# A change to a kernel

A Trainium2 kernel in Tile for eight cores. Each change is traced through the code before it is run; then its result is given, and at the end why.

## The inputs

From the reference program:

~~~python
D_MODEL = 1024
BATCH = 1
SEQ = 2048
DEPTH = 1
D_PLE = 256
A_HEADS = 4
A_DK = 128
A_DV = 128
A_WIDTH = A_HEADS * A_DK
B_HEADS = 8
B_DH = 64
B_WIDTH = B_HEADS * B_DH
D_MIX = A_WIDTH + B_WIDTH
IN_WIDTHS = (A_WIDTH, A_WIDTH, A_HEADS * A_DV, A_HEADS * A_DV,
             B_WIDTH, B_WIDTH, B_WIDTH, B_WIDTH)
D_IN = sum(IN_WIDTHS)
CHUNK = 64
Q_BLOCK = 128
EPS = 1e-6
kernel_name = "hymba_hgrn2_stickbreaking_trunk"
_first_inputs = setup_float32
_narrow_inputs = setup_float32
_drawn_inputs = setup_float32
def setup_float32(seed: int = 0) -> dict:
    key = jax.random.key(0)
    ks = jax.random.split(key, 14)
    f32 = jnp.float32
    nrm = lambda k, shape, s: jax.random.normal(k, shape, f32) * s
    return {
        "x": nrm(ks[0], (BATCH, SEQ, D_MODEL), 1.0),
        "p": nrm(ks[1], (DEPTH, BATCH, SEQ, D_PLE), 1.0),
        "norm_mix": 1.0 + nrm(ks[2], (DEPTH, D_MODEL), 0.02),
        "w_in": nrm(ks[3], (DEPTH, D_MODEL, D_IN), D_MODEL ** -0.5),
        "a_out_norm": 1.0 + nrm(ks[4], (DEPTH, A_HEADS * A_DV), 0.02),
        "b_out_norm": 1.0 + nrm(ks[5], (DEPTH, B_WIDTH), 0.02),
        "w_out": nrm(ks[6], (DEPTH, D_MIX, D_MODEL), 0.5 * D_MIX ** -0.5),
        "lb_logits": nrm(ks[7], (DEPTH, A_WIDTH), 0.1),
        "ple_gate_norm": 1.0 + nrm(ks[8], (DEPTH, D_MODEL), 0.02),
        "w_ple_gate": nrm(ks[9], (DEPTH, D_MODEL, D_MODEL), D_MODEL ** -0.5),
        "w_ple_proj": nrm(ks[10], (DEPTH, D_PLE, D_MODEL), D_PLE ** -0.5),
        "ple_post_norm": 1.0 + nrm(ks[11], (DEPTH, D_MODEL), 0.02),
        "final_norm": 1.0 + nrm(ks[12], (D_MODEL,), 0.02),
    }
def setup_float32(seed=0):
    import zlib
    import numpy as np
    out = dict(_first_inputs(seed))
    spreads = {}
    factors = {}
    for name, (base, spread) in spreads.items():
        noise = np.random.default_rng([zlib.crc32(name.encode()), seed]).standard_normal(out[name].shape)
        drawn = base * np.exp(spread * noise) if base else spread * noise
        out[name] = __import__('jax').numpy.asarray(drawn.astype(out[name].dtype))
    for name, factor in factors.items():
        out[name] = (out[name] * factor).astype(out[name].dtype)
    return out
def setup_float32(seed=0):
    out = dict(_narrow_inputs(seed))
    wider = {'norm_mix': 7.94,
     'a_out_norm': 12.0,
     'b_out_norm': 12.0,
     'ple_gate_norm': 12.0,
     'ple_post_norm': 6.91,
     'final_norm': 3.25}
    for name, times in wider.items():
        mean = out[name].mean()
        out[name] = (mean + times * (out[name] - mean)).astype(out[name].dtype)
    return out
def setup_float32(seed=0):
    import zlib
    import numpy as np
    out = dict(_drawn_inputs(seed))
    spreads = {}
    factors = {}
    for name, (base, spread) in spreads.items():
        noise = np.random.default_rng([zlib.crc32(name.encode()), seed]).standard_normal(out[name].shape)
        drawn = base * np.exp(spread * noise) if base else spread * noise
        out[name] = __import__('jax').numpy.asarray(drawn.astype(out[name].dtype))
    for name, factor in factors.items():
        out[name] = (out[name] * factor).astype(out[name].dtype)
    return out
def setup_inputs():
    return {k: jnp.asarray(v).astype(jnp.bfloat16) for k, v in setup_float32(0).items()}
~~~

## The kernel

This version passes the check below.

~~~python
import ml_dtypes
import numpy as np
import concourse.bass as bass
import concourse.tile as tile
from concourse import mybir
F32 = mybir.dt.float32
BF = mybir.dt.bfloat16
I32 = mybir.dt.int32
U8 = mybir.dt.uint8
ACT = mybir.ActivationFunctionType
ALU = mybir.AluOpType
AX = mybir.AxisListType
PSUM = bass.MemoryType.PSUM
RG = [list(range(8))]
EPS = 1e-6
def input_shard_spec():
    return {}
def _tables():
    p = np.arange(128)[:, None]
    ident = (p == np.arange(128)[None, :]).astype(np.float32)
    neg = np.where(np.arange(128)[None, :] >= p, -1e30, 0.0).astype(np.float32)
    masks = []
    for l in range(7):
        b = 1 << l
        m = np.arange(64 // b)[:, None] * (2 * b) + np.zeros((1, b), int)
        m = m.reshape(1, 64)
        masks.append(((p >= m) & (p < m + b)).astype(np.uint8))
    return np.concatenate([ident, neg], axis=1).astype(ml_dtypes.bfloat16), np.concatenate(masks, axis=1)
def kernel(tc, ins, outs):
    nc = tc.nc
    V, S, G, PE = nc.vector, nc.scalar, nc.gpsimd, nc.tensor
    pid = nc.partition_id()
    half = pid % 2
    head = pid // 2
    tab_np, mask_np = _tables()
    table = nc.inline_tensor(tab_np, name="ktab")
    mtable = nc.inline_tensor(mask_np, name="kmask")
    flags = nc.inline_tensor(
        np.repeat((np.arange(8) % 2).astype(np.float32)[:, None], 128, axis=1), name="kflag"
    )
    with (
        tc.tile_pool(name="cst", bufs=1) as cst,
        tc.tile_pool(name="bp", bufs=2) as bp,
        tc.tile_pool(name="sm", bufs=4) as sm,
        tc.tile_pool(name="pz", bufs=3, space=PSUM) as pz,
        tc.tile_pool(name="pt", bufs=2, space=PSUM) as ptp,
        tc.tile_pool(name="pm", bufs=2, space=PSUM) as pm,
        tc.tile_pool(name="po", bufs=1, space=PSUM) as po,
    ):
        early_cm = tc.tile_pool(name="early", bufs=1)
        early = early_cm.__enter__()
        wk = early
        xr = cst.tile([128, 2, 1024], BF, name="xr")
        nc.sync.dma_start(out=xr[:, 0, :], in_=ins["x"][0, bass.ds(pid * 128, 128), :])
        nc.sync.dma_start(out=xr[:, 1, :], in_=ins["x"][0, bass.ds(pid * 128 + 1024, 128), :])
        tabs = cst.tile([128, 256], BF, name="tabs")
        nc.scalar.dma_start(out=tabs[:], in_=table[:])
        ident = tabs[:, 0:128]
        negm = tabs[:, 128:256]
        gk = cst.tile([128, 24], BF, name="gk")
        nc.scalar.dma_start(out=gk[:, 16:24], in_=ins["norm_mix"][0, :].rearrange("(k p) -> p k", p=128))
        wB = early.tile([128, 8, 4, 64], BF, name="wB")
        for s in range(4):
            nc.sync.dma_start(
                out=wB[:, :, s, :],
                in_=ins["w_in"][0, :, bass.ds(pid * 64 + (2048 + 512 * s), 64)].rearrange("(k p) n -> p k n", p=128),
            )
        zero = cst.tile([128, 1], F32, name="zero")
        V.memset(zero[:], 0.0)
        def rsqrt(ssq, scale, n):
            m = sm.tile([128, n], F32, name="rs_m")
            V.tensor_scalar(out=m[:], in0=ssq, scalar1=0.5 * scale, scalar2=0.5 * EPS, op0=ALU.mult, op1=ALU.add)
            yi = sm.tile([128, n], I32, name="rs_y")
            V.tensor_scalar(out=yi[:], in0=m[:].bitcast(I32), scalar1=-0.5, scalar2=float(0x5EF759DF), op0=ALU.mult, op1=ALU.add)
            y = yi[:].bitcast(F32)
            t = sm.tile([128, n], F32, name="rs_t")
            for _ in range(2):
                if n == 1:
                    V.scalar_tensor_tensor(out=t[:], in0=y, scalar=y, in1=m[:], op0=ALU.mult, op1=ALU.mult)
                else:
                    V.tensor_tensor(out=t[:], in0=y, in1=y, op=ALU.mult)
                    V.tensor_tensor(out=t[:], in0=t[:], in1=m[:], op=ALU.mult)
                V.scalar_tensor_tensor(out=y, in0=t[:], scalar=-1.5, in1=y, op0=ALU.add, op1=ALU.mult)
            return yi
        uT = cst.tile([128, 2, 8, 8, 128], BF, name="uT")
        uTm = early.tile([128, 2, 8, 128], BF, name="uTm")
        junk = cst.tile([128, 1024], BF, name="junk")
        for hf in range(2):
            ssq = sm.tile([128, 1], F32, name="ssq")
            S.activation(junk[:], xr[:, hf, :], ACT.Square, accum_out=ssq[:])
            rs = rsqrt(ssq[:], 1.0 / 1024, 1)
            u = wk.tile([128, 1024], BF, name="u")
            V.tensor_scalar(out=u[:], in0=xr[:, hf, :], scalar1=rs[:].bitcast(F32), scalar2=None, op0=ALU.mult)
            pt = pm.tile([128, 8, 128], BF, name="ps")
            for k in range(8):
                PE.transpose(pt[:, k, :], u[:, k * 128:(k + 1) * 128], ident)
            V.tensor_tensor(out=uTm[:, hf], in0=pt[:], in1=gk[:, 16:24].unsqueeze(2).to_broadcast([128, 8, 128]), op=ALU.mult)
            with tc.collective(replica_groups=RG, shared_outs=[uT[:, hf]], sems=1, stream=f"u{hf}") as cc:
                (recv,) = cc.sems
                cc.remote_dma_broadcast_einops(uT[:, hf], uTm[:, hf], remote_sem=recv, repeat="R p k t -> S p R k t")
                cc.wait_inc(recv, 16, acquire=[uT[:, hf]])
        wA = early.tile([128, 8, 4, 128], BF, name="wA")
        for s in range(4):
            V.tensor_copy(wA[:, 0, s, 0:1], uTm[:, 1, 0, 0:1])
            nc.sync.dma_start(
                out=wA[:, :, s, :],
                in_=ins["w_in"][0, :, bass.ds(head * 128 + 512 * s, 128)].rearrange("(k p) n -> p k n", p=128),
            )
        flag = cst.tile([128, 1], F32, name="flag")
        nc.sync.dma_start(out=flag[:], in_=flags[bass.ds(pid, 1), :].rearrange("a p -> p a"))
        mask = cst.tile([128, 7, 64], U8, name="mask")
        nc.sync.dma_start(out=mask[:].rearrange("p a b -> p (a b)"), in_=mtable[:])
        nc.sync.dma_start(out=gk[:, 0:4], in_=ins["a_out_norm"][0, :].rearrange("(k p) -> p k", p=128))
        nc.sync.dma_start(out=gk[:, 4:8], in_=ins["b_out_norm"][0, :].rearrange("(k p) -> p k", p=128))
        nc.sync.dma_start(out=gk[:, 8:16], in_=ins["ple_gate_norm"][0, :].rearrange("(k p) -> p k", p=128))
        qT = cst.tile([64, 2048], BF, name="qT")
        kT = cst.tile([64, 2048], BF, name="kT")
        vB = cst.tile([128, 16, 64], BF, name="vB")
        gB = cst.tile([128, 16, 64], BF, name="gB")
        def proj_b(hf):
            for g in range(2):
                ps = pm.tile([128, 512], F32, name="ps")
                for k in range(8):
                    PE.matmul(
                        ps[:].rearrange("p (r t) -> p r t", r=4),
                        lhsT=wB[:, k, 0:2, :].rearrange("p a b -> p (a b)"),
                        rhs=uT[:, hf, 4 * g:4 * g + 4, k, :],
                        start=(k == 0), stop=(k == 7),
                    )
                c0 = hf * 1024 + g * 512
                V.tensor_copy(qT[:, c0:c0 + 512], ps[0:64, :])
                S.copy(kT[:, c0:c0 + 512], ps[64:128, :])
            for g in range(2):
                ps = pm.tile([128, 4, 2, 64], F32, name="ps")
                for r in range(4):
                    for k in range(8):
                        PE.matmul(
                            ps[:, r].rearrange("p a b -> p (a b)"),
                            lhsT=uT[:, hf, 4 * g + r, k, :],
                            rhs=wB[:, k, 2:4, :].rearrange("p a b -> p (a b)"),
                            start=(k == 0), stop=(k == 7),
                        )
                i0 = hf * 8 + g * 4
                V.tensor_copy(vB[:, i0:i0 + 4, :], ps[:, :, 0, :])
                sg = wk.tile([128, 4, 64], BF, name="sgB")
                S.activation(sg[:], ps[:, :, 1, :], ACT.Sigmoid)
                V.tensor_tensor(out=gB[:, i0:i0 + 4, :], in0=ps[:, :, 1, :], in1=sg[:], op=ALU.mult)
        def fold():
            for k in range(8):
                S.activation(wo[:, k, :], wo[:, k, :], ACT.Copy, scale=gkf[:, k:k + 1])
            for k in range(8):
                S.activation(wg[:, k, :], wg[:, k, :], ACT.Copy, scale=gkf[:, 8 + k:9 + k])
        pe = cst.tile([128, 2, 1024], BF, name="pe")
        def pe_rows():
            for hf in range(2):
                pt = pm.tile([128, 2, 128], BF, name="ps")
                for k in range(2):
                    PE.transpose(pt[:, k, :], pr[:, hf, k * 128:(k + 1) * 128], ident)
                pT = wk.tile([128, 2, 128], BF, name="pT")
                V.tensor_copy(pT[:], pt[:])
                pes = wk.tile([128, 1024], F32, name="pes")
                ssq = sm.tile([128, 2], F32, name="ssq2")
                for n in range(2):
                    sl = slice(n * 512, n * 512 + 512)
                    ps = pm.tile([128, 512], F32, name="ps")
                    for k in range(2):
                        PE.matmul(ps[:], lhsT=pT[:, k, :], rhs=wp[:, k, sl], start=(k == 0), stop=(k == 1))
                    S.copy(pes[:, sl], ps[:])
                    S.activation(junk[:, 0:512], pes[:, sl], ACT.Square, accum_out=ssq[:, n:n + 1])
                V.tensor_tensor(out=ssq[:, 0:1], in0=ssq[:, 0:1], in1=ssq[:, 1:2], op=ALU.add)
                rs = rsqrt(ssq[:, 0:1], 1.0 / 1024, 1)
                V.scalar_tensor_tensor(out=pe[:, hf, :], in0=pes[:], scalar=rs[:].bitcast(F32), in1=gpost[:], op0=ALU.mult, op1=ALU.mult)
        NC = 4
        Cb = [bp.tile([128, 2049], F32, name=f"C{a}", bufs=1) for a in range(NC)]
        for a in range(NC):
            V.memset(Cb[a][:, 2048:2049], 1.0)
        yB = [cst.tile([128, 8, 64], BF, name=f"yB{a}") for a in range(2)]
        yBr = [cst.tile([128, 8, 64], BF, name=f"yBr{a}") for a in range(2)]
        def b_tile(i, cnt, o_ps):
            n = 128 * (i + 1)
            C = Cb[cnt % NC]
            base = 2048 - n
            for hi in range(n, 0, -512):
                lo = max(hi - 512, 0)
                m = hi - lo
                zc = pz.tile([128, 512], F32, name="z")
                PE.matmul(zc[:, 0:m], lhsT=qT[:, i * 128:(i + 1) * 128], rhs=kT[:, lo:hi], start=True, stop=hi < n)
                if hi == n:
                    PE.matmul(zc[:, m - 128:m], lhsT=ident, rhs=negm, start=False, stop=True)
                S.activation(C[:, base + lo:base + hi], zc[:, 0:m], ACT.Sigmoid, scale=-0.125)
                init = 1.0 if hi == n else C[:, base + hi:base + hi + 1]
                V.tensor_tensor_scan(out=C[:, base + lo:base + hi][:, ::-1], data0=C[:, base + lo:base + hi][:, ::-1],
                                     data1=zero[:].to_broadcast([128, m]), initial=init, op0=ALU.mult, op1=ALU.add)
                w = bp.tile([128, 512], BF, name="w", bufs=4)
                G.tensor_tensor(out=w[:, 0:m], in0=C[:, base + lo + 1:base + hi + 1], in1=C[:, base + lo:base + hi], op=ALU.subtract)
                j0, j1 = lo // 128, hi // 128
                pt = ptp.tile([128, 4, 128], BF, name="pt")
                for j in range(j0, j1):
                    PE.transpose(pt[:, j - j0, :], w[:, (j - j0) * 128:(j - j0 + 1) * 128], ident)
                wT = bp.tile([128, 4, 128], BF, name="wT", bufs=4)
                S.copy(wT[:, 0:j1 - j0, :], pt[:, 0:j1 - j0, :])
                for j in range(j0, j1):
                    PE.matmul(o_ps, lhsT=wT[:, j - j0, :], rhs=vB[:, j, :],
                              start=(hi == n and j == j0), stop=(lo == 0 and j == j1 - 1))
        def b_finish(tiles, st, o4):
            sq = bp.tile([128, 4, 64], F32, name="sqB")
            S.activation(sq[:], o4[:], ACT.Square)
            ssq = sm.tile([128, 4], F32, name="ssq4")
            V.reduce_sum(ssq[:], sq[:], axis=AX.X)
            rs = rsqrt(ssq[:], 1.0 / 64, 4)
            V.tensor_tensor(out=sq[:], in0=o4[:], in1=rs[:].bitcast(F32).unsqueeze(2).to_broadcast([128, 4, 64]), op=ALU.mult)
            i0 = tiles[0]
            V.tensor_tensor(out=yB[st][:, i0 % 8:i0 % 8 + 4, :], in0=sq[:], in1=gB[:, i0:i0 + 4, :], op=ALU.mult)
        def post(st):
            yT = wk.tile([128, 8, 128], BF, name="yT")
            pa = pm.tile([128, 4, 128], BF, name="ps")
            for k in range(4):
                PE.transpose(pa[:, k, :], yAr[:, 2 * k + st, :], ident)
            S.copy(yT[:, 0:4, :], pa[:])
            pb = ptp.tile([128, 4, 128], BF, name="pt")
            for k in range(4):
                PE.transpose(pb[:, k, :], yBr[st][:, 2 * k:2 * k + 2, :].rearrange("p a b -> p (a b)"), ident)
            V.tensor_copy(yT[:, 4:8, :], pb[:])
            h = wk.tile([128, 1024], F32, name="h")
            hb = wk.tile([128, 1024], BF, name="hb")
            hT = wk.tile([128, 8, 128], BF, name="hT")
            ssq = sm.tile([128, 2], F32, name="ssq2")
            ps2 = [pm.tile([128, 512], F32, name="ps") for _ in range(2)]
            for ks in (range(0, 4), range(4, 8)):
                for n in range(2):
                    for k in ks:
                        PE.matmul(ps2[n][:], lhsT=yT[:, k, :], rhs=wo[:, k, n * 512:(n + 1) * 512],
                                  start=(k == 0), stop=(k == 7))
            for n in range(2):
                sl = slice(n * 512, n * 512 + 512)
                V.tensor_tensor(out=h[:, sl], in0=ps2[n][:], in1=xr[:, st, sl], op=ALU.add)
                S.copy(hb[:, sl], h[:, sl])
                pt = ptp.tile([128, 4, 128], BF, name="pt")
                for k in range(4):
                    PE.transpose(pt[:, k, :], hb[:, (4 * n + k) * 128:(4 * n + k + 1) * 128], ident)
                V.tensor_copy(hT[:, 4 * n:4 * n + 4, :], pt[:])
                S.activation(junk[:, sl], h[:, sl], ACT.Square, accum_out=ssq[:, n:n + 1])
            V.tensor_tensor(out=ssq[:, 0:1], in0=ssq[:, 0:1], in1=ssq[:, 1:2], op=ALU.add)
            rs = rsqrt(ssq[:, 0:1], 1.0 / 1024, 1)
            gt = wk.tile([128, 1024], BF, name="gt")
            ssq = sm.tile([128, 2], F32, name="ssq2")
            ps2 = [pm.tile([128, 512], F32, name="ps") for _ in range(2)]
            for ks in (range(0, 4), range(4, 8)):
                for n in range(2):
                    for k in ks:
                        PE.matmul(ps2[n][:], lhsT=hT[:, k, :], rhs=wg[:, k, n * 512:(n + 1) * 512],
                                  start=(k == 0), stop=(k == 7))
            for n in range(2):
                sl = slice(n * 512, n * 512 + 512)
                S.activation(gt[:, sl], ps2[n][:], ACT.Sigmoid, scale=rs[:].bitcast(F32))
                V.tensor_tensor(out=gt[:, sl], in0=gt[:, sl], in1=pe[:, st, sl], op=ALU.mult)
                V.tensor_tensor(out=h[:, sl], in0=h[:, sl], in1=gt[:, sl], op=ALU.add)
                S.activation(junk[:, sl], h[:, sl], ACT.Square, accum_out=ssq[:, n:n + 1])
            V.tensor_tensor(out=ssq[:, 0:1], in0=ssq[:, 0:1], in1=ssq[:, 1:2], op=ALU.add)
            rs = rsqrt(ssq[:, 0:1], 1.0 / 1024, 1)
            ob = wk.tile([128, 1024], BF, name="ob")
            V.scalar_tensor_tensor(out=ob[:], in0=h[:], scalar=rs[:].bitcast(F32), in1=gfin[:], op0=ALU.mult, op1=ALU.mult)
            return ob
        def out_rows(st, ob):
            og = uT[:, st].rearrange("p r k t -> p r (k t)")
            with tc.collective(replica_groups=RG, shared_outs=[og], sems=1, stream=f"o{st}") as cc:
                (recv,) = cc.sems
                cc.remote_dma_broadcast_einops(og, ob[:], remote_sem=recv, repeat="R p f -> S p R f")
                cc.wait_inc(recv, 16, acquire=[og])
            nc.sync.dma_start(out=outs[0][0, st * 1024:(st + 1) * 1024, :].rearrange("(r p) d -> p r d", p=128), in_=og)
        def send_yB(st):
            with tc.collective(replica_groups=RG, shared_outs=[yBr[st][:]], sems=1, stream=f"yB{st}") as cc:
                (recv,) = cc.sems
                cc.remote_dma_broadcast_einops(yBr[st][:], yB[st][:], remote_sem=recv, rearrange="R p S f -> S p R f")
                cc.wait_inc(recv, 16, acquire=[yBr[st][:]])
        def group(tiles):
            o4 = po.tile([128, 4, 64], F32, name="o4")
            for i in tiles:
                b_tile(i, cnt[0], o4[:, i % 4, :])
                cnt[0] += 1
                yield
            b_finish(tiles, tiles[0] // 8, o4)
        cnt = [0]
        order = tc.manual_schedule(engines={mybir.EngineType.Pool})
        order.__enter__()
        proj_b(0)
        with tc.high_priority(-100):
            proj_b(1)
        pr = cst.tile([128, 2, 256], BF, name="pr")
        wp = cst.tile([128, 2, 1024], BF, name="wp")
        gpost = cst.tile([128, 1024], BF, name="gpost")
        gfin = cst.tile([128, 1024], BF, name="gfin")
        wo = cst.tile([128, 8, 1024], BF, name="wo")
        wg = cst.tile([128, 8, 1024], BF, name="wg")
        def late_load(dst, src):
            V.tensor_copy(dst[tuple([slice(None)] + [0] * (len(dst.shape) - 2) + [slice(0, 1)])], gB[:, 4, 0:1])
            nc.sync.dma_start(out=dst, in_=src)
        late_load(pr[:, 0, :], ins["p"][0, 0, bass.ds(pid * 128, 128), :])
        late_load(pr[:, 1, :], ins["p"][0, 0, bass.ds(pid * 128 + 1024, 128), :])
        late_load(wp[:], ins["w_ple_proj"][0].rearrange("(k p) n -> p k n", p=128))
        late_load(gpost[:], ins["ple_post_norm"][0, :].partition_broadcast(128))
        for w, src in ((wo, "w_out"), (wg, "w_ple_gate")):
            for k in range(0, 8, 2):
                late_load(w[:, k:k + 2, :], ins[src][0, k * 128:(k + 2) * 128, :].rearrange("(k p) n -> p k n", p=128))
        late_load(gfin[:], ins["final_norm"][:].partition_broadcast(128))
        gkf = cst.tile([128, 16], F32, name="gkf")
        V.tensor_copy(gkf[:], gk[:, 0:16])
        for _ in group([0, 1, 2, 3]):
            pass
        for _ in group([4, 5, 6, 7]):
            pass
        send_yB(0)
        qP = cst.tile([128, 1024], BF, name="qP")
        kX = cst.tile([128, 1024], BF, name="kX")
        q0 = cst.tile([128, 1024], BF, name="q0")
        fT = cst.tile([128, 1024], F32, name="fT")
        vA = cst.tile([128, 8, 128], BF, name="vA")
        gA = cst.tile([128, 8, 128], BF, name="gA")
        for g in range(2):
            sl = slice(g * 512, g * 512 + 512)
            psq = pm.tile([128, 512], F32, name="ps")
            psf = pm.tile([128, 512], F32, name="ps")
            for w, ps in ((0, psq), (1, psf)):
                for k in range(8):
                    PE.matmul(
                        ps[:].rearrange("p (a r t) -> p a r t", a=1, r=4),
                        lhsT=wA[:, k, w, :],
                        rhs=uT[:, bass.ds(half, 1), 4 * g:4 * g + 4, k, :],
                        start=(k == 0), stop=(k == 7),
                    )
            sg = wk.tile([128, 512], BF, name="sgA")
            S.activation(sg[:], psq[:], ACT.Sigmoid)
            V.tensor_tensor(out=q0[:, sl], in0=psq[:], in1=sg[:], op=ALU.mult)
            S.activation(kX[:, sl], psf[:], ACT.Sigmoid, scale=-1.0)
            S.activation(fT[:, sl], psf[:], ACT.Sigmoid)
        for c2 in range(4):
            ps = pm.tile([128, 2, 2, 128], F32, name="ps")
            for r in range(2):
                for k in range(8):
                    PE.matmul(
                        ps[:, r].rearrange("p a b -> p (a b)"),
                        lhsT=uT[:, bass.ds(half, 1), 2 * c2 + r, k, :].rearrange("p a t -> p (a t)"),
                        rhs=wA[:, k, 2:4, :].rearrange("p a b -> p (a b)"),
                        start=(k == 0), stop=(k == 7),
                    )
            cs = slice(2 * c2, 2 * c2 + 2)
            V.tensor_copy(vA[:, cs, :], ps[:, :, 0, :])
            sg = wk.tile([128, 2, 128], BF, name="sgA")
            S.activation(sg[:], ps[:, :, 1, :], ACT.Sigmoid)
            V.tensor_tensor(out=gA[:, cs, :], in0=ps[:, :, 1, :], in1=sg[:], op=ALU.mult)
        early_cm.__exit__(None, None, None)
        late_cm = tc.tile_pool(name="late", bufs=1)
        wk = late_cm.__enter__()
        sc = cst.tile([128, 1024], BF, name="sc")
        for g in range(2):
            ps = pm.tile([128, 4, 128], F32, name="ps")
            for c in range(4):
                cc_ = slice((4 * g + c) * 128, (4 * g + c + 1) * 128)
                PE.matmul(ps[:, c, :], lhsT=kX[:, cc_], rhs=q0[:, cc_], start=True, stop=True)
            V.tensor_tensor(out=sc[:, g * 512:(g + 1) * 512].rearrange("p (c t) -> p c t", c=4), in0=ps[:],
                            in1=ident.unsqueeze(1).to_broadcast([128, 4, 128]), op=ALU.mult)
        V.tensor_tensor(out=qP[:], in0=q0[:], in1=fT[:], op=ALU.mult)
        T = fT
        for l in range(7):
            b = 1 << l
            n = 1024 // (2 * b)
            qv = qP[:].rearrange("p (n two b) -> p n two b", two=2, b=b)
            kv = kX[:].rearrange("p (n two b) -> p n two b", two=2, b=b)
            scv = sc[:].rearrange("p (c m two b) -> p c m two b", c=8, two=2, b=b)
            Tv = T[:].rearrange("p (n two) -> p n two", two=2)
            Tb = cst.tile([128, 2 * n], BF, name=f"Tb{l}")
            S.copy(Tb[:], T[:])
            Tbv = Tb[:].rearrange("p (n two) -> p n two", two=2)
            ps = pm.tile([128, 8, 64], F32, name="ps")
            m = 64 // b
            for c in range(8):
                PE.matmul(ps[:, c, :].rearrange("p (m b) -> p m b", b=b), lhsT=kX[:, c * 128:(c + 1) * 128],
                          rhs=qv[:, c * m:(c + 1) * m, 1, :], start=True, stop=True)
            for c in range(0, 8, 8):
                V.copy_predicated(
                    sc[:].rearrange("p (n two b) -> p n two b", two=2, b=b)[:, :, 1, :],
                    mask[:, l, :].unsqueeze(1).to_broadcast([128, 8, 64]),
                    ps[:].rearrange("p c (m b) -> p (c m) b", b=b),
                )
            V.tensor_tensor(out=qv[:, :, 1, :], in0=qv[:, :, 1, :], in1=Tbv[:, :, 0:1].to_broadcast([128, n, b]), op=ALU.mult)
            V.tensor_tensor(out=kv[:, :, 0, :], in0=kv[:, :, 0, :], in1=Tbv[:, :, 1:2].to_broadcast([128, n, b]), op=ALU.mult)
            Tn = cst.tile([128, n], F32, name=f"T{l}")
            V.tensor_tensor(out=Tn[:], in0=Tv[:, :, 0], in1=Tv[:, :, 1], op=ALU.mult)
            T = Tn
        kN = cst.tile([128, 8, 128], BF, name="kN")
        pt = pm.tile([128, 8, 128], BF, name="ps")
        for c in range(8):
            PE.transpose(pt[:, c, :], kX[:, c * 128:(c + 1) * 128], ident)
        S.copy(kN[:], pt[:])
        dS = [pm.tile([128, 4, 128], F32, name="ps") for _ in range(2)]
        for c in range(8):
            PE.matmul(dS[c // 4][:, c % 4, :], lhsT=kN[:, c, :], rhs=vA[:, c, :], start=True, stop=True)
        St = cst.tile([128, 9, 128], F32, name="St")
        D = cst.tile([128, 8], F32, name="D")
        V.memset(St[:, 0, :], 0.0)
        V.memset(D[:, 0:1], 1.0)
        for c in range(8):
            V.scalar_tensor_tensor(out=St[:, c + 1, :], in0=St[:, c, :], scalar=T[:, c:c + 1], in1=dS[c // 4][:, c % 4, :], op0=ALU.mult, op1=ALU.add)
            if c < 7:
                V.tensor_tensor(out=D[:, c + 1:c + 2], in0=D[:, c:c + 1], in1=T[:, c:c + 1], op=ALU.mult)
        Sl = cst.tile([128, 128], BF, name="Sl")
        V.tensor_copy(Sl[:], St[:, 8, :])
        Sall = cst.tile([128, 8, 128], BF, name="Sall")
        hi = group([12, 13, 14, 15])
        next(hi)
        next(hi)
        with tc.collective(replica_groups=RG, shared_outs=[Sall[:]], sems=1, stream=f"S") as cc:
            (recv,) = cc.sems
            cc.remote_dma_broadcast_einops(Sall[:], Sl[:], remote_sem=recv, repeat="R p f -> S p R f")
            cc.wait_inc(recv, 16, acquire=[Sall[:]])
        S0 = cst.tile([128, 128], F32, name="S0")
        V.tensor_scalar(out=S0[:], in0=Sall[:, bass.ds(head * 2, 1), :].rearrange("p a f -> p (a f)"), scalar1=flag[:], scalar2=None, op0=ALU.mult)
        Sb = cst.tile([128, 8, 128], BF, name="Sb")
        for c in range(8):
            V.scalar_tensor_tensor(out=Sb[:, c, :], in0=S0[:], scalar=D[:, c:c + 1], in1=St[:, c, :], op0=ALU.mult, op1=ALU.add)
        yA = cst.tile([128, 8, 128], BF, name="yA")
        for g in range(2):
            ps = pm.tile([128, 4, 128], F32, name="ps")
            for c in range(4):
                cc_ = slice((4 * g + c) * 128, (4 * g + c + 1) * 128)
                PE.matmul(ps[:, c, :], lhsT=sc[:, cc_], rhs=vA[:, 4 * g + c, :], start=True, stop=False)
                PE.matmul(ps[:, c, :], lhsT=qP[:, cc_], rhs=Sb[:, 4 * g + c, :], start=False, stop=True)
            sq = wk.tile([128, 4, 128], F32, name="sqA")
            S.activation(sq[:], ps[:], ACT.Square)
            ssq = sm.tile([128, 4], F32, name="ssq4")
            V.reduce_sum(ssq[:], sq[:], axis=AX.X)
            rs = rsqrt(ssq[:], 1.0 / 128, 4)
            V.tensor_tensor(out=sq[:], in0=ps[:], in1=rs[:].bitcast(F32).unsqueeze(2).to_broadcast([128, 4, 128]), op=ALU.mult)
            V.tensor_tensor(out=yA[:, 4 * g:4 * g + 4, :], in0=sq[:], in1=gA[:, 4 * g:4 * g + 4, :], op=ALU.mult)
        yAr = cst.tile([128, 8, 128], BF, name="yAr")
        next(hi)
        with tc.collective(replica_groups=RG, shared_outs=[yAr[:]], sems=1, stream=f"yA") as cc:
            (recv,) = cc.sems
            cc.remote_dma_broadcast_einops(yAr[:], yA[:], remote_sem=recv, rearrange="R p S f -> S p R f")
            cc.wait_inc(recv, 16, acquire=[yAr[:]])
        with tc.high_priority(-600):
            fold()
            pe_rows()
        next(hi)
        next(hi, None)
        ob = post(0)
        for _ in group([8, 9, 10, 11]):
            pass
        send_yB(1)
        out_rows(0, ob)
        out_rows(1, post(1))
        order.__exit__(None, None, None)
        late_cm.__exit__(None, None, None)
~~~

## The check

Each version is built for the chip and then run in the instruction-level simulator with its race detector on. The run must end, and the outputs must be finite and agree with the reference within bounds. A version can fail by a data race, a semaphore race, a deadlock, NaN or inf, wrong values, a read of memory that it has not written, or a refusal by the build. The simulator fills memory that was never written with NaN and refuses most reads of bytes that still belong to an earlier tile. Tile gives a tile its slot at its first write; tiles of one tag take their slots in the order in which the code first writes them, while other ready work may be reordered; a deadlock over slots is found when the kernel is built.

## Change 1, to the kernel above

~~~diff
--- before.py
+++ after.py
@@ -1,3 +1,4 @@
+import itertools
 import ml_dtypes
 import numpy as np
 import concourse.bass as bass
@@ -19,13 +20,13 @@
     p = np.arange(128)[:, None]
     ident = (p == np.arange(128)[None, :]).astype(np.float32)
     neg = np.where(np.arange(128)[None, :] >= p, -1e30, 0.0).astype(np.float32)
+    eye = (p % 64 == np.arange(64)[None, :]).astype(np.float32)
     masks = []
-    for l in range(7):
+    for l in range(6):
         b = 1 << l
-        m = np.arange(64 // b)[:, None] * (2 * b) + np.zeros((1, b), int)
-        m = m.reshape(1, 64)
-        masks.append(((p >= m) & (p < m + b)).astype(np.uint8))
-    return np.concatenate([ident, neg], axis=1).astype(ml_dtypes.bfloat16), np.concatenate(masks, axis=1)
+        m = (np.arange(32 // b)[:, None] * (2 * b) + np.zeros((1, b), int)).reshape(1, 32)
+        masks.append(((p % 64 >= m) & (p % 64 < m + b)).astype(np.uint8))
+    return np.concatenate([ident, neg, eye], axis=1).astype(ml_dtypes.bfloat16), np.concatenate(masks, axis=1)
 def kernel(tc, ins, outs):
     nc = tc.nc
     V, S, G, PE = nc.vector, nc.scalar, nc.gpsimd, nc.tensor
@@ -53,10 +54,11 @@
         xr = cst.tile([128, 2, 1024], BF, name="xr")
         nc.sync.dma_start(out=xr[:, 0, :], in_=ins["x"][0, bass.ds(pid * 128, 128), :])
         nc.sync.dma_start(out=xr[:, 1, :], in_=ins["x"][0, bass.ds(pid * 128 + 1024, 128), :])
-        tabs = cst.tile([128, 256], BF, name="tabs")
+        tabs = cst.tile([128, 320], BF, name="tabs")
         nc.scalar.dma_start(out=tabs[:], in_=table[:])
         ident = tabs[:, 0:128]
         negm = tabs[:, 128:256]
+        eye = tabs[:, 256:320]
         gk = cst.tile([128, 24], BF, name="gk")
         nc.scalar.dma_start(out=gk[:, 16:24], in_=ins["norm_mix"][0, :].rearrange("(k p) -> p k", p=128))
         wB = early.tile([128, 8, 4, 64], BF, name="wB")
@@ -65,8 +67,20 @@
                 out=wB[:, :, s, :],
                 in_=ins["w_in"][0, :, bass.ds(pid * 64 + (2048 + 512 * s), 64)].rearrange("(k p) n -> p k n", p=128),
             )
+        wo = cst.tile([128, 8, 1024], BF, name="wo")
+        wg = cst.tile([128, 8, 1024], BF, name="wg")
+        uTm = wo[:, 0:2, :].rearrange("p a (k t) -> p a k t", k=8)
+        wp = wg[:, 0:2, :]
+        gpost = wg[:, 2, :]
+        pr = wg[:, 3, 0:512].rearrange("p (a c) -> p a c", a=2)
+        nc.sync.dma_start(out=pr[:, 0, :], in_=ins["p"][0, 0, bass.ds(pid * 128, 128), :])
+        nc.sync.dma_start(out=pr[:, 1, :], in_=ins["p"][0, 0, bass.ds(pid * 128 + 1024, 128), :])
+        nc.sync.dma_start(out=wp, in_=ins["w_ple_proj"][0].rearrange("(k p) n -> p k n", p=128))
+        nc.sync.dma_start(out=gpost, in_=ins["ple_post_norm"][0, :].partition_broadcast(128))
+        warm = cst.tile([128, 1], F32, name="warm")
         zero = cst.tile([128, 1], F32, name="zero")
         V.memset(zero[:], 0.0)
+        S.activation(warm[:], zero[:], ACT.Sigmoid)
         def rsqrt(ssq, scale, n):
             m = sm.tile([128, n], F32, name="rs_m")
             V.tensor_scalar(out=m[:], in0=ssq, scalar1=0.5 * scale, scalar2=0.5 * EPS, op0=ALU.mult, op1=ALU.add)
@@ -83,7 +97,6 @@
                 V.scalar_tensor_tensor(out=y, in0=t[:], scalar=-1.5, in1=y, op0=ALU.add, op1=ALU.mult)
             return yi
         uT = cst.tile([128, 2, 8, 8, 128], BF, name="uT")
-        uTm = early.tile([128, 2, 8, 128], BF, name="uTm")
         junk = cst.tile([128, 1024], BF, name="junk")
         for hf in range(2):
             ssq = sm.tile([128, 1], F32, name="ssq")
@@ -108,11 +121,12 @@
             )
         flag = cst.tile([128, 1], F32, name="flag")
         nc.sync.dma_start(out=flag[:], in_=flags[bass.ds(pid, 1), :].rearrange("a p -> p a"))
-        mask = cst.tile([128, 7, 64], U8, name="mask")
+        mask = cst.tile([128, 6, 32], U8, name="mask")
+        V.memset(mask[:, 0, 0:1], 0)
         nc.sync.dma_start(out=mask[:].rearrange("p a b -> p (a b)"), in_=mtable[:])
-        nc.sync.dma_start(out=gk[:, 0:4], in_=ins["a_out_norm"][0, :].rearrange("(k p) -> p k", p=128))
-        nc.sync.dma_start(out=gk[:, 4:8], in_=ins["b_out_norm"][0, :].rearrange("(k p) -> p k", p=128))
-        nc.sync.dma_start(out=gk[:, 8:16], in_=ins["ple_gate_norm"][0, :].rearrange("(k p) -> p k", p=128))
+        for k, src in ((0, "a_out_norm"), (4, "b_out_norm"), (8, "ple_gate_norm")):
+            n = 8 if k == 8 else 4
+            nc.sync.dma_start(out=gk[:, k:k + n], in_=ins[src][0, :].rearrange("(k p) -> p k", p=128))
         qT = cst.tile([64, 2048], BF, name="qT")
         kT = cst.tile([64, 2048], BF, name="kT")
         vB = cst.tile([128, 16, 64], BF, name="vB")
@@ -158,18 +172,18 @@
                     PE.transpose(pt[:, k, :], pr[:, hf, k * 128:(k + 1) * 128], ident)
                 pT = wk.tile([128, 2, 128], BF, name="pT")
                 V.tensor_copy(pT[:], pt[:])
-                pes = wk.tile([128, 1024], F32, name="pes")
                 ssq = sm.tile([128, 2], F32, name="ssq2")
+                ps2 = [pm.tile([128, 512], F32, name="ps") for _ in range(2)]
                 for n in range(2):
                     sl = slice(n * 512, n * 512 + 512)
-                    ps = pm.tile([128, 512], F32, name="ps")
                     for k in range(2):
-                        PE.matmul(ps[:], lhsT=pT[:, k, :], rhs=wp[:, k, sl], start=(k == 0), stop=(k == 1))
-                    S.copy(pes[:, sl], ps[:])
-                    S.activation(junk[:, 0:512], pes[:, sl], ACT.Square, accum_out=ssq[:, n:n + 1])
+                        PE.matmul(ps2[n][:], lhsT=pT[:, k, :], rhs=wp[:, k, sl], start=(k == 0), stop=(k == 1))
+                    S.activation(junk[:, 0:512], ps2[n][:], ACT.Square, accum_out=ssq[:, n:n + 1])
                 V.tensor_tensor(out=ssq[:, 0:1], in0=ssq[:, 0:1], in1=ssq[:, 1:2], op=ALU.add)
                 rs = rsqrt(ssq[:, 0:1], 1.0 / 1024, 1)
-                V.scalar_tensor_tensor(out=pe[:, hf, :], in0=pes[:], scalar=rs[:].bitcast(F32), in1=gpost[:], op0=ALU.mult, op1=ALU.mult)
+                for n in range(2):
+                    sl = slice(n * 512, n * 512 + 512)
+                    V.scalar_tensor_tensor(out=pe[:, hf, sl], in0=ps2[n][:], scalar=rs[:].bitcast(F32), in1=gpost[:, sl], op0=ALU.mult, op1=ALU.mult)
         NC = 4
         Cb = [bp.tile([128, 2049], F32, name=f"C{a}", bufs=1) for a in range(NC)]
         for a in range(NC):
@@ -202,6 +216,7 @@
                 for j in range(j0, j1):
                     PE.matmul(o_ps, lhsT=wT[:, j - j0, :], rhs=vB[:, j, :],
                               start=(hi == n and j == j0), stop=(lo == 0 and j == j1 - 1))
+                yield
         def b_finish(tiles, st, o4):
             sq = bp.tile([128, 4, 64], F32, name="sqB")
             S.activation(sq[:], o4[:], ACT.Square)
@@ -276,40 +291,36 @@
         def group(tiles):
             o4 = po.tile([128, 4, 64], F32, name="o4")
             for i in tiles:
-                b_tile(i, cnt[0], o4[:, i % 4, :])
+                yield from b_tile(i, cnt[0], o4[:, i % 4, :])
                 cnt[0] += 1
-                yield
             b_finish(tiles, tiles[0] // 8, o4)
+        def adv(gen, n=99):
+            for _ in range(n):
+                if next(gen, "end") == "end":
+                    break
         cnt = [0]
         order = tc.manual_schedule(engines={mybir.EngineType.Pool})
         order.__enter__()
         proj_b(0)
         with tc.high_priority(-100):
             proj_b(1)
-        pr = cst.tile([128, 2, 256], BF, name="pr")
-        wp = cst.tile([128, 2, 1024], BF, name="wp")
-        gpost = cst.tile([128, 1024], BF, name="gpost")
         gfin = cst.tile([128, 1024], BF, name="gfin")
-        wo = cst.tile([128, 8, 1024], BF, name="wo")
-        wg = cst.tile([128, 8, 1024], BF, name="wg")
         def late_load(dst, src):
             V.tensor_copy(dst[tuple([slice(None)] + [0] * (len(dst.shape) - 2) + [slice(0, 1)])], gB[:, 4, 0:1])
             nc.sync.dma_start(out=dst, in_=src)
-        late_load(pr[:, 0, :], ins["p"][0, 0, bass.ds(pid * 128, 128), :])
-        late_load(pr[:, 1, :], ins["p"][0, 0, bass.ds(pid * 128 + 1024, 128), :])
-        late_load(wp[:], ins["w_ple_proj"][0].rearrange("(k p) n -> p k n", p=128))
-        late_load(gpost[:], ins["ple_post_norm"][0, :].partition_broadcast(128))
         for w, src in ((wo, "w_out"), (wg, "w_ple_gate")):
             for k in range(0, 8, 2):
                 late_load(w[:, k:k + 2, :], ins[src][0, k * 128:(k + 2) * 128, :].rearrange("(k p) n -> p k n", p=128))
         late_load(gfin[:], ins["final_norm"][:].partition_broadcast(128))
         gkf = cst.tile([128, 16], F32, name="gkf")
         V.tensor_copy(gkf[:], gk[:, 0:16])
-        for _ in group([0, 1, 2, 3]):
-            pass
-        for _ in group([4, 5, 6, 7]):
-            pass
+        pe_rows()
+        adv(group([0, 1, 2, 3]))
+        adv(group([4, 5, 6, 7]))
+        hi = itertools.chain(group([12, 13, 14, 15]), group([8, 9, 10, 11]))
+        adv(hi, 4)
         send_yB(0)
+        adv(hi, 2)
         qP = cst.tile([128, 1024], BF, name="qP")
         kX = cst.tile([128, 1024], BF, name="kX")
         q0 = cst.tile([128, 1024], BF, name="q0")
@@ -351,42 +362,55 @@
         early_cm.__exit__(None, None, None)
         late_cm = tc.tile_pool(name="late", bufs=1)
         wk = late_cm.__enter__()
-        sc = cst.tile([128, 1024], BF, name="sc")
+        sd = cst.tile([128, 8, 64], BF, name="sd")
+        sx = cst.tile([64, 8, 64], BF, name="sx")
         for g in range(2):
-            ps = pm.tile([128, 4, 128], F32, name="ps")
+            ps = pm.tile([128, 4, 64], F32, name="ps")
             for c in range(4):
-                cc_ = slice((4 * g + c) * 128, (4 * g + c + 1) * 128)
-                PE.matmul(ps[:, c, :], lhsT=kX[:, cc_], rhs=q0[:, cc_], start=True, stop=True)
-            V.tensor_tensor(out=sc[:, g * 512:(g + 1) * 512].rearrange("p (c t) -> p c t", c=4), in0=ps[:],
-                            in1=ident.unsqueeze(1).to_broadcast([128, 4, 128]), op=ALU.mult)
-        V.tensor_tensor(out=qP[:], in0=q0[:], in1=fT[:], op=ALU.mult)
+                for i in range(2):
+                    blk = slice((4 * g + c) * 128 + 64 * i, (4 * g + c) * 128 + 64 * i + 64)
+                    PE.matmul(ps[64 * i:64 * i + 64, c, :], lhsT=kX[:, blk], rhs=q0[:, blk], start=True, stop=True)
+            V.tensor_tensor(out=sd[:, 4 * g:4 * g + 4, :], in0=ps[:], in1=eye.unsqueeze(1).to_broadcast([128, 4, 64]), op=ALU.mult)
+            V.tensor_tensor(out=qP[:, g * 512:(g + 1) * 512], in0=q0[:, g * 512:(g + 1) * 512], in1=fT[:, g * 512:(g + 1) * 512], op=ALU.mult)
         T = fT
         for l in range(7):
             b = 1 << l
             n = 1024 // (2 * b)
             qv = qP[:].rearrange("p (n two b) -> p n two b", two=2, b=b)
             kv = kX[:].rearrange("p (n two b) -> p n two b", two=2, b=b)
-            scv = sc[:].rearrange("p (c m two b) -> p c m two b", c=8, two=2, b=b)
             Tv = T[:].rearrange("p (n two) -> p n two", two=2)
             Tb = cst.tile([128, 2 * n], BF, name=f"Tb{l}")
             S.copy(Tb[:], T[:])
             Tbv = Tb[:].rearrange("p (n two) -> p n two", two=2)
-            ps = pm.tile([128, 8, 64], F32, name="ps")
-            m = 64 // b
-            for c in range(8):
-                PE.matmul(ps[:, c, :].rearrange("p (m b) -> p m b", b=b), lhsT=kX[:, c * 128:(c + 1) * 128],
-                          rhs=qv[:, c * m:(c + 1) * m, 1, :], start=True, stop=True)
-            for c in range(0, 8, 8):
+            if l < 6:
+                m = 32 // b
+                ps = pm.tile([128, 8, 32], F32, name="ps")
+            else:
+                ps = pm.tile([64, 8, 64], F32, name="ps")
+            for g in range(2):
+                for c in range(4 * g, 4 * g + 4):
+                    if l == 6:
+                        PE.matmul(ps[:, c, :], lhsT=kX[:, c * 128:c * 128 + 64], rhs=qP[:, c * 128 + 64:c * 128 + 128], start=True, stop=True)
+                        continue
+                    for i in range(2):
+                        PE.matmul(ps[64 * i:64 * i + 64, c, :].rearrange("p (m b) -> p m b", b=b),
+                                  lhsT=kX[:, c * 128 + 64 * i:c * 128 + 64 * i + 64],
+                                  rhs=qv[:, (2 * c + i) * m:(2 * c + i + 1) * m, 1, :], start=True, stop=True)
+                ns = slice(g * n // 2, (g + 1) * n // 2)
+                V.tensor_tensor(out=qv[:, ns, 1, :], in0=qv[:, ns, 1, :], in1=Tbv[:, ns, 0:1].to_broadcast([128, n // 2, b]), op=ALU.mult)
+                G.tensor_tensor(out=kv[:, ns, 0, :], in0=kv[:, ns, 0, :], in1=Tbv[:, ns, 1:2].to_broadcast([128, n // 2, b]), op=ALU.mult)
+            if l < 6:
                 V.copy_predicated(
-                    sc[:].rearrange("p (n two b) -> p n two b", two=2, b=b)[:, :, 1, :],
-                    mask[:, l, :].unsqueeze(1).to_broadcast([128, 8, 64]),
+                    sd[:].rearrange("p c (m two b) -> p (c m) two b", two=2, b=b)[:, :, 1, :],
+                    mask[:, l, :].unsqueeze(1).to_broadcast([128, 8, 32]),
                     ps[:].rearrange("p c (m b) -> p (c m) b", b=b),
                 )
-            V.tensor_tensor(out=qv[:, :, 1, :], in0=qv[:, :, 1, :], in1=Tbv[:, :, 0:1].to_broadcast([128, n, b]), op=ALU.mult)
-            V.tensor_tensor(out=kv[:, :, 0, :], in0=kv[:, :, 0, :], in1=Tbv[:, :, 1:2].to_broadcast([128, n, b]), op=ALU.mult)
+            else:
+                S.copy(sx[:], ps[:])
             Tn = cst.tile([128, n], F32, name=f"T{l}")
             V.tensor_tensor(out=Tn[:], in0=Tv[:, :, 0], in1=Tv[:, :, 1], op=ALU.mult)
             T = Tn
+            adv(hi, 1)
         kN = cst.tile([128, 8, 128], BF, name="kN")
         pt = pm.tile([128, 8, 128], BF, name="ps")
         for c in range(8):
@@ -406,46 +430,47 @@
         Sl = cst.tile([128, 128], BF, name="Sl")
         V.tensor_copy(Sl[:], St[:, 8, :])
         Sall = cst.tile([128, 8, 128], BF, name="Sall")
-        hi = group([12, 13, 14, 15])
-        next(hi)
-        next(hi)
-        with tc.collective(replica_groups=RG, shared_outs=[Sall[:]], sems=1, stream=f"S") as cc:
+        adv(hi, 3)
+        with tc.collective(replica_groups=RG, shared_outs=[Sall[:]], sems=1, stream="S") as cc:
             (recv,) = cc.sems
             cc.remote_dma_broadcast_einops(Sall[:], Sl[:], remote_sem=recv, repeat="R p f -> S p R f")
             cc.wait_inc(recv, 16, acquire=[Sall[:]])
-        S0 = cst.tile([128, 128], F32, name="S0")
+        adv(hi, 4)
+        Sb = cst.tile([128, 8, 128], BF, name="Sb")
+        S.copy(Sb[:], St[:, 0:8, :])
+        qD = cst.tile([128, 8, 128], BF, name="qD")
+        for c in range(8):
+            S.activation(qD[:, c, :], qP[:, c * 128:(c + 1) * 128], ACT.Copy, scale=D[:, c:c + 1])
+        S0 = cst.tile([128, 128], BF, name="S0")
         V.tensor_scalar(out=S0[:], in0=Sall[:, bass.ds(head * 2, 1), :].rearrange("p a f -> p (a f)"), scalar1=flag[:], scalar2=None, op0=ALU.mult)
-        Sb = cst.tile([128, 8, 128], BF, name="Sb")
-        for c in range(8):
-            V.scalar_tensor_tensor(out=Sb[:, c, :], in0=S0[:], scalar=D[:, c:c + 1], in1=St[:, c, :], op0=ALU.mult, op1=ALU.add)
         yA = cst.tile([128, 8, 128], BF, name="yA")
         for g in range(2):
             ps = pm.tile([128, 4, 128], F32, name="ps")
-            for c in range(4):
-                cc_ = slice((4 * g + c) * 128, (4 * g + c + 1) * 128)
-                PE.matmul(ps[:, c, :], lhsT=sc[:, cc_], rhs=vA[:, 4 * g + c, :], start=True, stop=False)
-                PE.matmul(ps[:, c, :], lhsT=qP[:, cc_], rhs=Sb[:, 4 * g + c, :], start=False, stop=True)
-            sq = wk.tile([128, 4, 128], F32, name="sqA")
-            S.activation(sq[:], ps[:], ACT.Square)
+            for j in range(4):
+                c = 4 * g + j
+                PE.matmul(ps[0:64, j, :], lhsT=sd[0:64, c, :], rhs=vA[0:64, c, :], start=True, stop=False)
+                PE.matmul(ps[64:128, j, :], lhsT=sd[64:128, c, :], rhs=vA[64:128, c, :], start=True, stop=False)
+                PE.matmul(ps[64:128, j, :], lhsT=sx[:, c, :], rhs=vA[0:64, c, :], start=False, stop=False)
+                PE.matmul(ps[:, j, :], lhsT=qP[:, c * 128:(c + 1) * 128], rhs=Sb[:, c, :], start=False, stop=False)
+                PE.matmul(ps[:, j, :], lhsT=qD[:, c, :], rhs=S0[:], start=False, stop=True)
             ssq = sm.tile([128, 4], F32, name="ssq4")
-            V.reduce_sum(ssq[:], sq[:], axis=AX.X)
+            for j in range(4):
+                S.activation(junk[:, 0:128], ps[:, j, :], ACT.Square, accum_out=ssq[:, j:j + 1])
             rs = rsqrt(ssq[:], 1.0 / 128, 4)
-            V.tensor_tensor(out=sq[:], in0=ps[:], in1=rs[:].bitcast(F32).unsqueeze(2).to_broadcast([128, 4, 128]), op=ALU.mult)
-            V.tensor_tensor(out=yA[:, 4 * g:4 * g + 4, :], in0=sq[:], in1=gA[:, 4 * g:4 * g + 4, :], op=ALU.mult)
+            yb = wk.tile([128, 4, 128], BF, name="yb")
+            for j in range(4):
+                S.activation(yb[:, j, :], ps[:, j, :], ACT.Copy, scale=rs[:, j:j + 1].bitcast(F32))
+            V.tensor_tensor(out=yA[:, 4 * g:4 * g + 4, :], in0=yb[:], in1=gA[:, 4 * g:4 * g + 4, :], op=ALU.mult)
         yAr = cst.tile([128, 8, 128], BF, name="yAr")
-        next(hi)
-        with tc.collective(replica_groups=RG, shared_outs=[yAr[:]], sems=1, stream=f"yA") as cc:
+        adv(hi, 4)
+        with tc.collective(replica_groups=RG, shared_outs=[yAr[:]], sems=1, stream="yA") as cc:
             (recv,) = cc.sems
             cc.remote_dma_broadcast_einops(yAr[:], yA[:], remote_sem=recv, rearrange="R p S f -> S p R f")
             cc.wait_inc(recv, 16, acquire=[yAr[:]])
         with tc.high_priority(-600):
             fold()
-            pe_rows()
-        next(hi)
-        next(hi, None)
         ob = post(0)
-        for _ in group([8, 9, 10, 11]):
-            pass
+        adv(hi)
         send_yB(1)
         out_rows(0, ob)
         out_rows(1, post(1))
~~~

### Trace

1. Hunks in order.
- Tables: `eye` [128,64] added, so `tabs` is 320 wide; six masks of 32 columns.
- `wo`, `wg` allocated early; `uTm`, `wp`, `gpost`, `pr` become views of them; four loads move up; `warm` added.
- Own `uTm` tile removed; `mask` is [128,6,32]; `gk` loads become a loop.
- `pe_rows`: drops `pes`, keeps two `ps` tiles.
- `b_tile` yields per chunk; `group`, `adv` and `hi` drive it.
- Old late loads of `pr`, `wp`, `gpost` removed; `pe_rows()` moves up.
- Scan: `sd` [128,8,64] and `sx` [64,8,64] replace `sc`; the `kv` product goes to GpSimd.
- Output: `qD`, bf16 `S0`, five matmuls per chunk; `fold()` stays late, without `pe_rows()`.

2. Tables. Width 128+128+64 = 320 matches `tabs`. Masks give 6·32 = 192 columns, matching `mask[:].rearrange("p a b -> p (a b)")`. For l=0, b=1, m = 0,2,..,62; for l=5, b=32, m is 0 repeated 32 times, so rows 0..31 of each half are selected. Shapes agree.

3. `uTm = wo[:, 0:2, :]...`. It is written for hf 0 and 1, read by both broadcasts and by `V.tensor_copy(wA[:, 0, s, 0:1], uTm[:, 1, 0, 0:1])`. The next writer of these bytes is `late_load(w[:, k:k + 2, :], ...)` with w=wo, k=0, later in code. It shares the tile `wo`, so the write is ordered after the tracked reads. No loss here: every reader of `uTm` stands above that load.

4. Same question for `wg`: does every reader of `wp`, `gpost` and `pr` stand above the load that replaces them? The views are
- `wp = wg[:, 0:2, :]`
- `gpost = wg[:, 2, :]`
- `pr = wg[:, 3, 0:512]...`

Their loads are at the top, on the sync queue. The only readers are in `pe_rows`: the transposes of `pr[:, hf, ...]`, the matmuls with `rhs=wp[:, k, sl]`, and `in1=gpost[:, sl]`. Defining `pe_rows` issues nothing; its single call is the added line after `V.tensor_copy(gkf[:], gk[:, 0:16])`.

Above that call stands the context loop `for w, src in ((wo, "w_out"), (wg, "w_ple_gate")):` with `for k in range(0, 8, 2)`. Trips for `wg`:
- k=0: `late_load(wg[:, 0:2, :], ins["w_ple_gate"][0, 0:256, :])`, over `wp`.
- k=2: `wg[:, 2:4, :]` from rows 256..511, over `gpost` and `pr`.
- k=4 and k=6: slots 4..7, which no view uses.

Each trip first does a one-column `V.tensor_copy` and then a DMA of the whole slice.

5. Could scheduling still place `pe_rows` before those loads? Dependencies come from the order in which instructions are traced. The DMA writes `wg[:, 0:2, :]` first and the matmul reads it afterwards, a read after write; reordering is only for ready work, and these matmuls wait for the DMA. The `high_priority(-100)` block covers only `proj_b(1)`, and `manual_schedule` names only Pool. So on every schedule `pe_rows` reads gate weights.

6. What is computed: `pr` holds rows 384..511 of `w_ple_gate`, columns 0..511; `wp` holds rows 0..255; `gpost` holds rows 256..383, a different row in each partition. All are written and finite. Entries have spread 1024^-0.5 = 1/32. The product over 256 terms has spread about 16/1024 = 0.016, mean square about 2.4e-4, far above EPS, so `rsqrt` stays finite. After normalising, `pe` is about 1 times 1/32 = 0.03 and unrelated to the input `p`. The right value is about 1 times a gain near 1.

In `post`, `gt` is a sigmoid near 0.5 times `pe`, added to `h`, whose rows have size near 1. A term of about 0.5 per element is replaced by about 0.015 of unrelated numbers. `final_norm` only scales rows and columns, so the loss stays in the output, in all rows.

7. Does anything stop the run earlier? `pe_rows` and the tag `ps` (two slots): `pt` takes one, is freed by `V.tensor_copy(pT[:], pt[:])`, and `ps2[0]`, `ps2[1]` take both until the two `scalar_tensor_tensor` reads. Those reads need only `ssq`, fed from the same tiles, so there is no slot cycle. Each has one PSUM tensor input, as the Trainium skill's PSUM page requires.

8. `hi` counts: tiles 12..15 give 4 chunks each, 16 yields; tiles 8..11 give 3 each, 12 yields. Advances before `post(0)`: 4+2+7+3+4+4 = 24. The 17th `next` runs `b_finish` of the first group and opens the next `o4`; 8 yields into 8..11 are done, and `adv(hi)` takes the rest. `yB[1]` slots 4..7 and then 0..3 are written before `send_yB(1)`. Closed.

9. GpSimd: `G.tensor_tensor(out=kv[...], in0=kv[...], in1=Tbv[...])` has SBUF operands only. At l=0, g=0 it writes the even `kX` columns of 0..511 after the eight matmuls of their four chunks; g=1 matmuls read columns 512..1023. Disjoint. At l=6, the final update of each half comes after its matmuls, `sx` comes from the 64-partition `ps`, then `kN` transposes `kX`.

10. `ps[64:128, j, :]` takes `lhsT=sd[64:128, c, :]` (row tile 64) and then `lhsT=sx[:, c, :]` on partitions 0:64 (row tile 0), into one bank and the same quadrants. The Trainium skill's PSUM page says different row tiles may not write one bank at once, and queue order between TensorE instructions is not such a guard. On a chip that is a collision hazard. Whether the simulator's detector models TensorE against TensorE is not shown, so this stays a possible second fault, possibly met earlier in the run.

11. Accumulation there: `start=True` on each half clears that half's quadrants across the bank; j-1 has already had its last matmul by then, so only bits, not sums, are lost. The closing matmuls cover all 128 partitions with bits set. Sums are right. The scalars `D[:, c:c + 1]` and `rs[:, j:j + 1]` are written before use.

12. Weighing. The certain fault is step 4: the gate weights overwrite the per-layer projection, gain and input before `pe_rows` reads them, ordered by dependency and hence no race, finite throughout. The row-tile hazard of step 10 is possible only. The run should end with finite outputs that miss the reference.

Verdict before the run: it gives wrong values (chance of passing: 3 in 100).

### Result

The version failed with a data race.

~~~text
concourse.bass_interp.WorkerRaceCondition: Worker process crashed during simulation: 1 (exit code 1), 2 (exit code 1), 3 (exit code 1), 4 (exit code 1), 5 (exit code 1), 6 (exit code 1), 7 (exit code 1), 8 (exit code 1)
Worker 1 raised bass_rust.PsumBankConflict: PSUM bank conflict (core 0): PE WRITE(ps_1482) and the earlier PE WRITE(ps_1482) both use PSUM bank 5, partitions 64-95, and nothing orders them: the earlier instruction is PE instruction #1332 and engine PE is only synchronized with PE instructions through #1312. PSUM collision: two Tensor Engine matmuls from different row tiles (stationary operands at SBUF partitions 64 and 0, tiling mode 64x64) write the same PSUM bank quadrant (partitions 64-127 and 64-127) without ordering. The PE array runs different row tiles of one tiling mode concurrently; o [cut]
Prior Instruction I-1484 :  PE Matmult out=[dt.float32@ps_1482_set+32768:[[512, 64], [1, 128]]] in=[dt.bfloat16@vA_838_set+65536:[[1024, 64], [1, 128]], dt.bfloat16@sd_974_set+32768:[[512, 64], [1, 64]]] start_tensor_calc=True stop_tensor_calc=False tile_size=(64, 64) tile_position=(64, 64) ldweights=False  layer=timed_kernel
Current Instruction I-1485 :  PE Matmult out=[dt.float32@ps_1482_set+32768:[[512, 64], [1, 128]]] in=[dt.bfloat16@vA_838_set:[[1024, 64], [1, 128]], dt.bfloat16@sx_975_set:[[512, 64], [1, 64]]] start_tensor_calc=False stop_tensor_calc=False tile_size=(64, 64) tile_position=(0, 64) ldweights=False  layer=timed_kernel
Prior Instruction Traceback:
File "kernel.py", line 452, in kernel
PE.matmul(ps[64:128, j, :], lhsT=sd[64:128, c, :], rhs=vA[64:128, c, :], start=True, stop=False)
~~~

## Trying a fix

Step 10 found it: I-1484 is the sd[64:128] matmul from row tile 64, I-1485 the sx matmul from row tile 0, both into bank 5. One 128-row stationary must serve both. Step 4's overwrite of wp, gpost and pr is mended by calling pe_rows() before the loads.

~~~diff
--- before.py
+++ after.py
@@ -309,4 +309,5 @@
             V.tensor_copy(dst[tuple([slice(None)] + [0] * (len(dst.shape) - 2) + [slice(0, 1)])], gB[:, 4, 0:1])
             nc.sync.dma_start(out=dst, in_=src)
+        pe_rows()
         for w, src in ((wo, "w_out"), (wg, "w_ple_gate")):
             for k in range(0, 8, 2):
@@ -315,5 +316,4 @@
         gkf = cst.tile([128, 16], F32, name="gkf")
         V.tensor_copy(gkf[:], gk[:, 0:16])
-        pe_rows()
         adv(group([0, 1, 2, 3]))
         adv(group([4, 5, 6, 7]))
@@ -364,5 +364,5 @@
         wk = late_cm.__enter__()
         sd = cst.tile([128, 8, 64], BF, name="sd")
-        sx = cst.tile([64, 8, 64], BF, name="sx")
+        sx = cst.tile([128, 8, 64], BF, name="sx")
         for g in range(2):
             ps = pm.tile([128, 4, 64], F32, name="ps")
@@ -407,5 +407,6 @@
                 )
             else:
-                S.copy(sx[:], ps[:])
+                S.copy(sx[0:64, :, :], ps[:])
+                S.copy(sx[64:128, :, :], sd[64:128, :, :])
             Tn = cst.tile([128, n], F32, name=f"T{l}")
             V.tensor_tensor(out=Tn[:], in0=Tv[:, :, 0], in1=Tv[:, :, 1], op=ALU.mult)
@@ -450,6 +451,5 @@
                 c = 4 * g + j
                 PE.matmul(ps[0:64, j, :], lhsT=sd[0:64, c, :], rhs=vA[0:64, c, :], start=True, stop=False)
-                PE.matmul(ps[64:128, j, :], lhsT=sd[64:128, c, :], rhs=vA[64:128, c, :], start=True, stop=False)
-                PE.matmul(ps[64:128, j, :], lhsT=sx[:, c, :], rhs=vA[0:64, c, :], start=False, stop=False)
+                PE.matmul(ps[64:128, j, :], lhsT=sx[:, c, :], rhs=vA[:, c, :], start=True, stop=False)
                 PE.matmul(ps[:, j, :], lhsT=qP[:, c * 128:(c + 1) * 128], rhs=Sb[:, c, :], start=False, stop=False)
                 PE.matmul(ps[:, j, :], lhsT=qD[:, c, :], rhs=S0[:], start=False, stop=True)
~~~

The upper half becomes one 128-row contraction over sx, whose upper rows copy the finished sd, so no output matmul starts at partition 64. Its sum is unchanged, and sx keeps 1024 bytes per partition. pe_rows() now reads its own operands, and the gate load waits for those reads. The risks are a hidden fault in the remote sends or Pool order and the bf16 rounding of S0; both look modest. Chance of passing: 80 in 100.

The patched version passed the check.

The pass confirms that the two edits together suffice for the check; neither was run alone, and nothing was run on a chip. The patch cures both faults, at the price of one more ScalarE copy and of gate loads that wait for `pe_rows()`. "One 128-row stationary must serve both" is too strong: an ordering between the two matmuls would also do. "No output matmul starts at partition 64" holds for the stationary operands, not for the outputs; one output still starts at `ps[64:128]`.

## Why change 1 failed

The deciding rule is stated by the message and by the Trainium skill's PSUM page: matmuls from different row tiles of one tiling mode may not write one bank and quadrant without ordering, and software must supply it. Tile adds nothing to queue order between two adjacent matmuls that write one PSUM tile.

Before the change, `lhsT=sc[:, cc_]` and `lhsT=qP[:, cc_]` both covered all 128 partitions, so this accumulation had no row tiles to collide.

On a chip. The same page reports measured error 1004 at four or more fp32 columns per matmul, and these write 128.

The trace in hindsight. Step 10 found the exact pair, quoted its operands and cited the rule, then filed it as "possible" because the detector's treatment of TensorE pairs was "not shown". The check fails a version by a data race, and the code puts nothing but the TensorE queue between the two adjacent matmuls, so the fault is more than a possible one. Step 12 ranked the `wg` overwrite above it, although that shows only in the final comparison, which a run stopped by the detector never reaches.

Steps 4 to 6 stand as a second fault by the code: `pe_rows()` was called after `late_load` had replaced `wp`, `gpost` and `pr`. Wrong values from it were never seen in a run. The patched version does not have it, since `pe_rows()` is called before those loads.

Step 11's "bits, not sums, are lost" is a claim about values and could not excuse the collision. Step 8's count of 24 advances is right: 16 plus 8.

To carry over. When a change splits a matmul into operands of fewer than 128 partitions, compare the start partitions of the stationary operands, and the tiling modes, of all matmuls that write one PSUM bank and quadrant; different row tiles of one tiling mode there need an ordering beyond the TensorE queue. A race comes before any fault seen only when outputs are compared.
